# Tail of the last MLP: final w2 group reordered by output tile, overlapped residual and norm sums, regrouped output stores

A Trainium2 kernel in raw Bass, reviewed for correctness before it was run.

## The reference

~~~python
import jax, jax.numpy as jnp
from jax import lax
import numpy as np
D_MODEL = 2048
BATCH = 1
SEQ = 256
DEPTH = 2
N_META = 16
FNET_HEADS = 4
FNET_HEAD_DIM = D_MODEL // 8
FNET_WIDTH = FNET_HEADS * FNET_HEAD_DIM
CONV_HEADS = 4
CONV_HEAD_DIM = D_MODEL // 8
CONV_WIDTH = CONV_HEADS * CONV_HEAD_DIM
CONV_KERNEL = 31
SC_WIDTH = D_MODEL
SC_KERNEL = 3
D_FF = 4 * D_MODEL
N_EVEN = (DEPTH + 1) // 2
N_ODD = DEPTH // 2
AB_IN = FNET_WIDTH + 2 * CONV_WIDTH
AB_OUT = FNET_WIDTH + CONV_WIDTH
EPS = 1e-6
kernel_name = "hybrid_fnet_conformer_shortconv_encoder"
def rms_norm(x, g):
    xf = x.astype(jnp.float32)
    y = xf * lax.rsqrt(jnp.mean(xf * xf, axis=-1, keepdims=True) + EPS)
    return (y * g.astype(jnp.float32)).astype(x.dtype)
def depthwise_conv_centred(h, w):
    k = w.shape[0]
    pad = (k - 1) // 2
    return lax.conv_general_dilated(
        h, w[:, None, :].astype(h.dtype), window_strides=(1,),
        padding=[(pad, pad)], dimension_numbers=("NWC", "WIO", "NWC"),
        feature_group_count=h.shape[-1])
def fourier_mix(u):
    f = jnp.fft.fft2(u.astype(jnp.float32), axes=(1, 3), norm="ortho")
    return jnp.real(f).astype(u.dtype)
def conformer_conv(v, conv_w, conv_b, ln_g, ln_b):
    a, gate = jnp.split(v, 2, axis=-1)
    h = a * jax.nn.sigmoid(gate)
    h = depthwise_conv_centred(h, conv_w) + conv_b.astype(h.dtype)
    b_, l_, _ = h.shape
    hg = h.reshape(b_, l_, CONV_HEADS, CONV_HEAD_DIM).astype(jnp.float32)
    mu = jnp.mean(hg, axis=-1, keepdims=True)
    var = jnp.mean(jnp.square(hg - mu), axis=-1, keepdims=True)
    hg = ((hg - mu) * lax.rsqrt(var + EPS)).reshape(b_, l_, CONV_WIDTH)
    hg = hg * ln_g.astype(jnp.float32) + ln_b.astype(jnp.float32)
    return jax.nn.silu(hg).astype(v.dtype)
def even_mixer(xn, w_in, w_out, conv_w, conv_b, ln_g, ln_b):
    b_, l_, _ = xn.shape
    proj = xn @ w_in
    u = proj[..., :FNET_WIDTH]
    v = proj[..., FNET_WIDTH:]
    ya = fourier_mix(u.reshape(b_, l_, FNET_HEADS, FNET_HEAD_DIM)).reshape(b_, l_, FNET_WIDTH)
    yb = conformer_conv(v, conv_w, conv_b, ln_g, ln_b)
    return jnp.concatenate([ya, yb], axis=-1) @ w_out
def odd_mixer(xn, w_in, conv_w, w_out):
    gb, gc, hin = jnp.split(xn @ w_in, 3, axis=-1)
    y = gb * depthwise_conv_centred(gc * hin, conv_w)
    return y @ w_out
def sq_relu_mlp(xn, w1, w2):
    return jnp.square(jax.nn.relu(xn @ w1)) @ w2
def setup_inputs(seed: int = 0) -> dict:
    key = jax.random.key(seed)
    ks = jax.random.split(key, 20)
    nrm = jax.random.normal
    f32 = jnp.float32
    d = D_MODEL
    return {
        "x": nrm(ks[0], (BATCH, SEQ, d), f32),
        "meta_tokens": nrm(ks[1], (N_META, d), f32),
        "norm_mix_g": 1.0 + 0.02 * nrm(ks[2], (DEPTH, d), f32),
        "norm_mlp_g": 1.0 + 0.02 * nrm(ks[3], (DEPTH, d), f32),
        "norm_final_g": 1.0 + 0.02 * nrm(ks[4], (d,), f32),
        "ab_w_in": nrm(ks[5], (N_EVEN, d, AB_IN), f32) * d ** -0.5,
        "ab_w_out": nrm(ks[6], (N_EVEN, AB_OUT, d), f32) * AB_OUT ** -0.5,
        "ab_conv_w": nrm(ks[7], (N_EVEN, CONV_KERNEL, CONV_WIDTH), f32) * CONV_KERNEL ** -0.5,
        "ab_conv_b": 0.01 * nrm(ks[8], (N_EVEN, CONV_WIDTH), f32),
        "ab_ln_g": 1.0 + 0.02 * nrm(ks[9], (N_EVEN, CONV_WIDTH), f32),
        "ab_ln_b": 0.01 * nrm(ks[10], (N_EVEN, CONV_WIDTH), f32),
        "c_w_in": nrm(ks[11], (N_ODD, d, 3 * SC_WIDTH), f32) * d ** -0.5,
        "c_conv_w": nrm(ks[12], (N_ODD, SC_KERNEL, SC_WIDTH), f32) * SC_KERNEL ** -0.5,
        "c_w_out": nrm(ks[13], (N_ODD, SC_WIDTH, d), f32) * SC_WIDTH ** -0.5,
        "mlp_w1": nrm(ks[14], (DEPTH, d, D_FF), f32) * d ** -0.5,
        "mlp_w2": nrm(ks[15], (DEPTH, D_FF, d), f32) * D_FF ** -0.5,
    }
def reference(x, meta_tokens, norm_mix_g, norm_mlp_g, norm_final_g,
              ab_w_in, ab_w_out, ab_conv_w, ab_conv_b, ab_ln_g, ab_ln_b,
              c_w_in, c_conv_w, c_w_out, mlp_w1, mlp_w2):
    b_ = x.shape[0]
    meta = jnp.broadcast_to(meta_tokens[None].astype(x.dtype), (b_, N_META, D_MODEL))
    h = jnp.concatenate([meta, x], axis=1)
    for layer in range(DEPTH):
        hn = rms_norm(h, norm_mix_g[layer])
        i = layer // 2
        if layer % 2 == 0:
            h = h + even_mixer(hn, ab_w_in[i], ab_w_out[i], ab_conv_w[i],
                               ab_conv_b[i], ab_ln_g[i], ab_ln_b[i])
        else:
            h = h + odd_mixer(hn, c_w_in[i], c_conv_w[i], c_w_out[i])
        h = h + sq_relu_mlp(rms_norm(h, norm_mlp_g[layer]), mlp_w1[layer], mlp_w2[layer])
    h = rms_norm(h, norm_final_g)
    return h[:, N_META:, :]
_drawn_inputs = setup_inputs
def setup_inputs(seed=0):
    import zlib
    import numpy as np
    out = dict(_drawn_inputs(seed))
    spreads = {}
    factors = {'norm_final_g': 8.161,
     'ab_conv_b': 6.285,
     'ab_ln_g': 4.769,
     'ab_ln_b': 26.333,
     'norm_mlp_g': 4.056}
    for name, (base, spread) in spreads.items():
        noise = np.random.default_rng([zlib.crc32(name.encode()), seed]).standard_normal(out[name].shape)
        drawn = base * np.exp(spread * noise) if base else spread * noise
        out[name] = __import__('jax').numpy.asarray(drawn.astype(out[name].dtype))
    for name, factor in factors.items():
        out[name] = (out[name] * factor).astype(out[name].dtype)
    return out
~~~

## The kernel before

This version passed the check below.

Parts that the change does not touch are left out, as marked.

~~~python
from contextlib import ExitStack
import numpy as np
import concourse.bass as bass
from concourse import mybir
F32 = mybir.dt.float32
F32R = mybir.dt.float32r
ALU = mybir.AluOpType
ACT = mybir.ActivationFunctionType
P = 128
D = 2048
META, SEQ = 16, 256
L = META + SEQ
DFF = 4 * D
KT = D // P
HEADS, HEAD_DIM = 4, D // 8
TAPS, PAD = 31, 15
CONV_TILES = HEADS * HEAD_DIM // P
EPS = 1e-6
COLS = 512
M = COLS // P
CHUNK_K = 4
SLAB_K = 2
SLABS = KT // SLAB_K
RAW = 4
RING = 4
# ... lines 26 to 30 left out
S_IN, S_OUT_A, S_OUT_B, S_MLP0 = 0, 48, 72, 80
S_C_IN, S_C_OUT, S_MLP1, S_END = 336, 432, 464, 720
CHUNKS = S_END // 2
QUARTERS = 4
GQ, SQ = 8, 64
C_GAIN = 0
C_CONV = C_GAIN + 5 * KT
C_BIAS = C_CONV + CONV_TILES * TAPS
C_LNG = C_BIAS + CONV_TILES
C_LNB = C_LNG + CONV_TILES
C_SHORT = C_LNB + CONV_TILES
C_END = C_SHORT + KT * 3
TOK = 96
HALF_DFT = HEAD_DIM // 2 + 1
TOK_AT = (0, TOK, L - TOK)
def trunk(nc, weights, x, params, dft_ch, dft_seq, out):
    with ExitStack() as ctx:
        def sb(name, shape, dt=F32):
            return ctx.enter_context(nc.sbuf_tensor(name, shape, dt))
        def sem(name):
            return ctx.enter_context(nc.semaphore(name))
        h = sb("h", [P, KT, L])
        xs = sb("xs", [P, 2 * KT * L], F32R)
        hid = sb("hid", [P, 2, KT, L], F32R)
        raw = sb("raw", [P, RAW, CHUNK_K * COLS])
# ... lines 56 to 79 left out
        banks = ctx.enter_context(nc.psum_tensor("banks", [P, 2 * M, COLS], F32))
# ... lines 81 to 143 left out
        block = ctx.enter_context(nc.Block())
        def psum(parity, n, at=0):
            return banks[:, M * parity:M * parity + M, at:at + n]
        def tiles(t, g, lo):
            return t[:, M * g:M * g + M, lo:L]
        def over(tok, n_tiles, lo=0):
            return tok[:, lo:L].unsqueeze(1).broadcast_to([P, n_tiles, L - lo])
        def ch_bank(hd):
# ... lines 152 to 154 left out
        def seq_psum(hd):
            return banks[:, seq_bank(hd):seq_bank(hd) + 2, 0:N1]
        def gain(norm, tile):
            return par[:, C_GAIN + norm * KT + tile:C_GAIN + norm * KT + tile + 1]
        @block.sync
        def _(sp):
            def load_chunk(n, slot, refill):
                if refill:
                    sp.wait_ge(low_ready, (n - RAW + 1) * 2)
                src = weights[n, :, :] if isinstance(n, int) else weights[bass.ds(n, 1), :, :]
                if not isinstance(n, int):
                    src = src.rearrange("a p c -> p (a c)")
                sp.dma_start(raw[:, slot, :], src).then_inc(raw_landed[slot], 16)
            half = CHUNK_K * COLS // 2
            sp.dma_start(h[:, 0:2, :], x[:, 0:2, :]).then_inc(x_first, 16)
            sp.dma_start(raw[:, 0, 0:half], weights[0, :, 0:half]).then_inc(first_landed, 16)
            sp.dma_start(h[:, 2:M, :], x[:, 2:M, :]).then_inc(x_landed[0], 16)
            sp.dma_start(raw[:, 0, half:], weights[0, :, half:]).then_inc(raw_landed[0], 16)
            for n in range(1, RAW):
                sp.dma_start(h[:, M * n:M * n + M, :], x[:, M * n:M * n + M, :]).then_inc(x_landed[n], 16)
                load_chunk(n, n, False)
            with sp.Fori(1, CHUNKS // RAW) as r:
                for slot in range(RAW):
                    load_chunk(r * RAW + slot, slot, True)
            for n in range(KT // 2):
                sp.wait_ge(normed, 2 * n + 2)
                sp.dma_start(out[:, 2 * n:2 * n + 2, :], h[:, 2 * n:2 * n + 2, FROM2:]).then_inc(stored, 16)
            sp.wait_ge(stored, 16 * (KT // 2))
        @block.gpsimd
        def _(pool):
            pool.memset(eps[:, :], EPS).then_inc(consts_set, 1)
            pool.memset(ones[:, :], 1.0).then_inc(consts_set, 1)
            pool.memset(conv_in[:, :, 0:PAD], 0.0).then_inc(consts_set, 1)
            pool.memset(conv_in[:, :, PAD + L:], 0.0).then_inc(consts_set, 1)
            pool.wait_ge(x_landed[2], 16)
            pool.dma_start(par[:, C_CONV:], params[:, C_CONV:]).then_inc(par_landed, 16)
            pool.dma_start(raw_ch, dft_ch).then_inc(ch_landed, 16)
            pool.dma_start(raw_seq, dft_seq).then_inc(seq_landed, 16)
            def sum_squares(norm, lo, quarters=KT // M):
                per_norm = KT // M - 1
                for q in range(1, quarters if norm else 3):
                    pool.wait_ge(squared, norm * (KT // M) + q + 1)
                    if q > 1:
                        pool.wait_ge(summed, norm * per_norm + q - 1)
                    pool.tensor_tensor(ssum[:, :, lo:], ssum[:, :, lo:], sq4[:, :, lo:],
                                       ALU.add).then_inc(summed, 1)
                if norm == 0:
                    return
                pool.wait_ge(summed, norm * per_norm + quarters - 1)
                pool.tensor_tensor(ssum[:, 0:2, lo:], ssum[:, 0:2, lo:], ssum[:, 2:4, lo:],
                                   ALU.add).then_inc(ssum_ready, 1)
                pool.wait_ge(ssum_ready, 2 * norm + 1)
                pool.tensor_tensor(ssum[:, 0, lo:], ssum[:, 0, lo:], ssum[:, 1, lo:],
                                   ALU.add).then_inc(ssum_ready, 1)
            def fold(dst, src, wait, count, done):
                pool.wait_ge(wait, count)
                pool.tensor_tensor(dst, src[0], src[1], ALU.add).then_inc(done, 1)
            sum_squares(0, 0)
            pool.wait_ge(total_ready, 1)
            def head_sum(hd):
                fold(ssum[:, hd, FROM1:], [conv[:, 2 * hd + i, FROM1:] for i in range(2)],
# ... lines 216 to 233 left out
        def _(pe):
            def product(dst, w, v, start, stop):
                pe.matmul(dst, w[0], v[0], start=start, stop=False)
                pe.matmul(dst, w[0], v[1], start=False, stop=False)
                return pe.matmul(dst, w[1], v[0], start=False, stop=stop)
            def wide_product(bank, w, v, start, stop):
                n = v[0].shape[-1]
                pe.matmul(bank[:, 0:2 * n].rearrange("p (s n) -> p s n", s=2), w[0], v[1],
                          start=start, stop=False)
                return pe.matmul(bank[:, 0:n], w[1], v[0], start=False, stop=stop)
            def group(slab0, index, parity, moving, lo, n_slabs=SLABS, tile0=0, ready=None, side=None,
                      ring0=0):
                if not isinstance(index, int) or index >= 2:
                    pe.wait_ge(banks_free, index - 1)
                for s in range(n_slabs):
                    pe.wait_ge(low_ready, slab0 + (s + 1))
                    if ready:
                        ready(s)
                    for m in range(M):
                        for t in range(SLAB_K):
# ... lines 254 to 262 left out
                            else:
                                last = product(banks[:, M * parity + m, 0:L - lo], w,
                                               (moving[:, 0, k, lo:L], moving[:, 1, k, lo:L]),
                                               start, stop)
                    last.then_inc(slab_used, 1)
                    if side and s in side:
                        side[s]()
            def x_tiles(norm):
                return lambda s: pe.wait_ge(x_ready, norm * SLABS + s + 1)
            def norm_total(norm, lo):
                def run():
                    pe.wait_ge(ssum_ready, 2 * norm + 2)
                    if norm:
                        pe.wait_ge(banks_free, (G_IN, G_MLP0, G_C_IN, G_MLP1)[norm])
                    pe.matmul(banks[:, M, 0:L - lo], ones[:, :], ssum[:, 0, lo:],
                              start=True, stop=True).then_inc(total_ready, 1)
                return run
            def final_total():
                pe.wait_ge(ssum_ready, 2 * 4 + 2)
                pe.wait_ge(banks_free, G_END - 1)
                pe.matmul(banks[:, 0, 0:N2], ones[:, :], ssum[:, 0, FROM2:], start=True, stop=False)
                for m in range(M):
                    pe.wait_ge(tail_sq, m + 1)
                    last = pe.matmul(banks[:, 0, 0:N2], ones[:, :], sq4[:, m, FROM2:],
                                     start=False, stop=m == M - 1)
                last.then_inc(total_ready, 1)
            def x_phase(slab0, index0, pairs, norm, lo):
                group(slab0, index0, 0, xs4, lo, ready=x_tiles(norm), side={6: norm_total(norm, lo)})
                pe.wait_ge(root_ready, norm + 1)
                group(slab0 + SLABS, index0 + 1, 1, xs4, lo)
                if pairs > 1:
                    with pe.Fori(1, pairs) as i:
                        for par_ in range(2):
                            group(i * (2 * SLABS) + (slab0 + SLABS * par_), i * 2 + (index0 + par_),
                                  par_, xs4, lo)
            def hid_phase(slab0, index0, pairs, lo, ready):
                with pe.Fori(0, pairs) as i:
                    for par_ in range(2):
                        group(i * (2 * SLABS) + (slab0 + SLABS * par_), i * 2 + (index0 + par_),
                              par_, hid, lo, ready=ready)
            def mlp(slab0, index0, norm, lo, hid0):
                x_phase(slab0, index0, 2, norm, lo)
                hid_phase(slab0 + SQ // 2, index0 + GQ // 2, 2, lo,
                          lambda s: s % 2 == 0 and pe.wait_ge(hid_ready, hid0 + s // 2 + 1))
                with pe.Fori(1, QUARTERS) as q:
                    with pe.Fori(0, 2) as i:
                        for par_ in range(2):
                            group(q * SQ + i * (2 * SLABS) + (slab0 + SLABS * par_),
                                  q * GQ + i * 2 + (index0 + par_), par_, xs4, lo)
                    with pe.Fori(0, 2) as i:
                        for par_ in range(2):
                            group(q * SQ + i * (2 * SLABS) + (slab0 + SQ // 2 + SLABS * par_),
                                  q * GQ + i * 2 + (index0 + GQ // 2 + par_), par_, hid, lo,
                                  ready=lambda s: s % 2 == 0 and pe.wait_ge(
                                      hid_ready, q * 4 + (hid0 + s // 2 + 1)))
            def channel_dft(hd):
                pe.wait_ge(u_ready, hd // 2 + 1)
                if hd == 0:
                    pe.wait_ge(ln_centred, 2)
                if hd == 1:
                    pe.wait_ge(banks_free, G_OUT_A)
                for t, at in enumerate(TOK_AT):
                    for k in range(2):
                        u = hid[:, :, KT // 2 + 2 * hd + k, at:at + TOK]
                        last = product(banks[0:TOK, ch_bank(hd) + t, 0:2 * HALF_DFT], (u[:, 0], u[:, 1]),
                                       (tch[:, 0, k, :], tch[:, 1, k, :]), k == 0, k == 1)
                last.then_inc(ch_done, 1)
            def sequence_dft(hd):
                pe.wait_ge(v_ready, hd + 1)
# ... lines 332 to 335 left out
                for j in range(2):
                    for f in range(2):
                        for t in range(3):
# ... lines 339 to 341 left out
                            last = product(banks[:, seq_bank(hd) + j, 0:N1], (v[:, 0], v[:, 1]),
                                           (table[:, 0], table[:, 1]), f + t == 0, f == 1 and t == 2)
                last.then_inc(seq_done, 1)
            def ln_total(hd, bank, ready, done):
                pe.wait_ge(ready, hd + 1)
                pe.matmul(banks[:, bank, 0:N1], ones[:, :], ssum[:, hd, FROM1:],
                          start=True, stop=True).then_inc(done, 1)
            def ln_totals(heads, free, bank, ready, done):
                def run():
                    if free:
                        pe.wait_ge(banks_free, free)
                    for n, hd in enumerate(heads):
                        ln_total(hd, bank + n, ready, done)
# ... lines 355 to 385 left out
                    pe.wait_ge(ln_root, 3)
                group(S_OUT_A + n_a * g, G_OUT_A + g, g % 2, hid, FROM1, n_slabs=n_a,
                      ready=mixed if g == 0 else None, side=sides[g], ring0=n_a * g)
            pe.wait_ge(ln_root, 4)
            for g in range(4):
                group(S_OUT_B + n_b * g, G_OUT_B + g, g % 2, hid, FROM1, n_slabs=n_b,
                      tile0=SLAB_K * n_a, ready=(lambda s: pe.wait_ge(yb_ready, s + 3)) if g == 0 else None,
                      ring0=n_b * g)
            mlp(S_MLP0, G_MLP0, 1, FROM1, 0)
            x_phase(S_C_IN, G_C_IN, 6, 2, FROM1)
            hid_phase(S_C_OUT, G_C_OUT, 2, FROM2,
                      lambda s: s % 2 == 0 and pe.wait_ge(gated_ready, s // 2 + 1))
            mlp(S_MLP1, G_MLP1, 3, FROM2, QUARTERS * 4)
            final_total()
        @block.scalar
        def _(act):
            def high(slab0, j):
                slab, chunk_slot = slab0 + j, (j // 2) % RAW
                if isinstance(slab, int) and slab == 0:
                    act.wait_ge(first_landed, 16)
                elif j % 2 == 0 or isinstance(slab, int) and slab == 1:
                    loads = j // (2 * RAW) + 1
                    act.wait_ge(raw_landed[chunk_slot], slab0 * (16 // (2 * RAW)) + 16 * loads)
                if not isinstance(slab, int) or slab >= RING:
                    act.wait_ge(slab_used, slab - (RING - 1))
                src = raw[:, chunk_slot, SLAB_K * COLS * (j % 2):SLAB_K * COLS * (j % 2 + 1)]
                act.activation(wh[:, j % RING, :, :], src.rearrange("p (t c) -> p t c", t=SLAB_K),
                               ACT.Copy).then_inc(high_ready, 1)
            def slabs(slab0, lo, hi):
                for j in range(lo, hi):
                    high(slab0, j)
            def split_x(norm, g, lo, residual=None):
                if residual is not None:
                    act.wait_ge(banks_free, residual)
                gained(norm, g, lo)
                square(norm, g, lo)
            def gained(norm, g, lo, first=0, end=M):
                for t in range(M * g + first, M * g + end):
                    act.activation(xs4[:, 0, t, lo:], h[:, t, lo:], ACT.Copy,
                                   scale=gain(norm, t)).then_inc(x_high, 1)
            def square(norm, g, lo):
                if g == 0 and norm:
                    act.wait_ge(total_ready, norm)
                if g > 1:
                    act.wait_ge(summed, norm * (KT // M - 1) + g - 1)
                dst = ssum if g == 0 else sq4
                act.activation(dst[:, :, lo:], tiles(h, g, lo), ACT.Square).then_inc(squared, 1)
            def norm_root(norm, lo):
                act.wait_ge(total_ready, norm + 1)
                bank = M if norm < 4 else 0
                act.activation(rstd[:, lo:], banks[:, bank, 0:L - lo], ACT.Sqrt,
                               bias=eps[:, :], scale=1.0 / D).then_inc(root_ready, 1)
            def relu_split(r, slab_end, index, parity, g, lo):
                if lo == FROM2:
                    act.wait_ge(slab_used, slab_end)
                    act.activation(act4[:, :, lo:], psum(parity, N2, N2), ACT.Copy).then_inc(low_half, 1)
                    act.wait_ge(joined, r - 4 * QUARTERS + 1)
                else:
                    act.wait_ge(banks_free, index + 1)
                act.activation(sq4[:, :, lo:], act4[:, :, lo:], ACT.Square).then_inc(relu_sq, 1)
                act.wait_ge(relu_sq, r + 1)
                act.activation(tiles(hid[:, 0], g, lo), sq4[:, :, lo:], ACT.Copy).then_inc(relu_high, 1)
            def glu(g):
                act.wait_ge(banks_free, g + 1)
                act.activation(sq4[:, 0:2, :], act4[:, 2:4, :], ACT.Sigmoid).then_inc(glu_sig, 1)
            def split_channel_table():
                act.wait_ge(ch_landed, 16)
                act.activation(tch[:, 0, :, :], raw_ch, ACT.Copy).then_inc(table_high, 1)
            def split_sequence_table():
                act.wait_ge(seq_landed, 16)
                act.activation(tseq[:, 0, :, 0:2, :], raw_seq, ACT.Copy).then_inc(table_high, 1)
                act.activation(tseq[:, 0, :, 2, :], raw_seq[:, :, 1, :], ACT.Copy, scale=-1.0).then_inc(table_high, 1)
            def first_taps(pair):
# ... lines 459 to 500 left out
            E = RING
            EARLY = 2
# ... lines 503 to 559 left out
            slabs(S_OUT_A, 24, 25)
            ln_roots(3, 1)
            act.activation(warm[:, 4:5], eps[:, :], ACT.Silu)
            ln_silu(2)
            ln_silu(3)
            split_yb(2)
            slabs(S_OUT_A, 25, 26)
            split_yb(3)
            slabs(S_OUT_A, 26, 30)
            split_x(1, 0, FROM1, G_OUT_B + 1)
            slabs(S_OUT_A, 30, 32)
            split_x(1, 1, FROM1, G_OUT_B + 2)
            def mlp(slab0, norm, lo, index0, r0, next_norm, next_lo):
                def quarter(q, first=False, last=False):
                    s0, r = q * SQ + slab0, q * 4 + r0
                    for g in range(GQ):
                        if g == 0 and first and norm == 1:
                            slabs(s0, 0, 2)
                            split_x(norm, 2, lo, index0 - 1)
                            slabs(s0, 2, E)
                        else:
                            slabs(s0, SLABS * g + (EARLY if g == 1 and first else 0), SLABS * g + E)
                        if g == 0 and first:
                            split_x(norm, 3, lo, index0)
                        if 1 <= g <= 4:
                            relu_split(r + (g - 1), s0 + SLABS * g, q * GQ + (index0 + g - 1),
                                       (g - 1) % 2, g - 1, lo)
                        if g > 4 and last:
                            if next_norm < 4:
                                split_x(next_norm, g - 5, next_lo, index0 + 3 * GQ + g)
                            else:
                                act.wait_ge(banks_free, index0 + 3 * GQ + g)
                                square(4, g - 5, next_lo)
                                act.wait_ge(squared, 4 * (KT // M) + g - 4)
                                for t in range(M * (g - 5), M * (g - 4)):
                                    act.activation(h[:, t, next_lo:], h[:, t, next_lo:], ACT.Copy,
                                                   scale=gain(4, t)).then_inc(scaled, 1)
                        slabs(s0, SLABS * g + E, SLABS * g + SLABS)
                        if g == 0 and first:
                            slabs(s0, SLABS, SLABS + EARLY)
                            norm_root(norm, lo)
                quarter(0, first=True)
                with act.Fori(1, QUARTERS - 1) as q:
                    quarter(q)
                quarter(QUARTERS - 1, last=True)
            mlp(S_MLP0, 1, FROM1, G_MLP0, 0, 2, FROM1)
            def gated_three(i, first=False):
                for k in range(3):
                    s0 = i * (3 * SLABS) + (S_C_IN + SLABS * k)
                    slabs(s0, EARLY if k == 1 and first else 0, E)
# ... lines 610 to 618 left out
            def split_gated_at(j):
                split_gated(j)
            for i in range(4):
                gated_three(i, first=(i == 0))
            for g in range(4):
                slabs(S_C_OUT + SLABS * g, 0, E)
                if g == 0:
                    split_gated(3)
                else:
                    split_x(3, g - 1, FROM2, G_C_OUT + g)
                slabs(S_C_OUT + SLABS * g, E, SLABS)
            mlp(S_MLP1, 3, FROM2, G_MLP1, 4 * QUARTERS, 4, FROM2)
            for m in range(M):
                if m == 0:
                    act.wait_ge(summed, 4 * (KT // M - 1) + 2)
                act.wait_ge(joined, 4 * QUARTERS + m // 2 + 1)
                act.activation(sq4[:, m, FROM2:], h[:, KT - M + m, FROM2:], ACT.Square).then_inc(tail_sq, 1)
            norm_root(4, FROM2)
        @block.vector
        def _(dve):
            def low(slab, j):
                dve.wait_ge(high_ready, slab + 1)
                src = raw[:, (j // 2) % RAW, SLAB_K * COLS * (j % 2):SLAB_K * COLS * (j % 2 + 1)]
                dve.tensor_tensor(wl[:, j % RING, :, :], src.rearrange("p (t c) -> p t c", t=SLAB_K),
                                  wh[:, j % RING, :, :].bitcast(F32), ALU.subtract).then_inc(low_ready, 1)
            def slabs(slab0, lo, hi):
                for j in range(lo, hi):
                    low(slab0 + j, j)
            def split_x(norm, g, lo, first=0, end=M):
                for t in range(M * g + first, M * g + end):
                    dve.wait_ge(x_high, norm * KT + t + 1)
                    last = dve.scalar_tensor_tensor(xs4[:, 1, t, lo:], h[:, t, lo:], gain(norm, t),
                                                    xs4[:, 0, t, lo:].bitcast(F32), ALU.mult, ALU.subtract)
                    if t % 2 == 1:
                        last.then_inc(x_ready, 1)
            def group_done(slab_end, index):
                dve.wait_ge(slab_used, slab_end)
                if not isinstance(index, int) or index > 0:
                    dve.wait_ge(banks_free, index)
            def residual(g, slab_end, index, parity, lo, nth=None):
                group_done(slab_end, index)
                if lo == FROM2:
                    dve.tensor_tensor(tiles(h, g, lo), tiles(h, g, lo), psum(parity, N2, N2),
                                      ALU.add).then_inc(halves, 1)
                    dve.wait_ge(halves, nth + 1)
                dve.tensor_tensor(tiles(h, g, lo), tiles(h, g, lo), psum(parity, L - lo),
                                  ALU.add).then_inc(banks_free, 1)
            def scale(dst, slab_end, index, lo):
                group_done(slab_end, index)
                dve.tensor_tensor(dst, psum(index % 2, L - lo), over(rstd, M, lo),
                                  ALU.mult).then_inc(banks_free, 1)
            def reciprocal(norm, lo):
                dve.wait_ge(root_ready, norm + 1)
                dve.reciprocal(rstd[:, lo:], rstd[:, lo:]).then_inc(rstd_ready, 1)
                dve.wait_ge(rstd_ready, norm + 1)
            def low_of(dst, src, high_t, wait, count, done):
                dve.wait_ge(wait, count)
                dve.tensor_tensor(dst, src, high_t.bitcast(F32), ALU.subtract).then_inc(done, 1)
            def relu_split(r, g, slab_end, index, parity, lo):
                group_done(slab_end, index)
                if lo == FROM2:
                    n = r - 4 * QUARTERS + 1
                    dve.wait_ge(low_half, n)
                    dve.tensor_tensor(act4[:, :, lo:], psum(parity, N2), act4[:, :, lo:],
                                      ALU.add).then_inc(banks_free, 1)
                    dve.wait_ge(banks_free, index + 1)
                    dve.scalar_tensor_tensor(act4[:, :, lo:], act4[:, :, lo:], 0.0, over(rstd, M, lo),
                                             ALU.max, ALU.mult).then_inc(joined, 1)
                else:
                    dve.scalar_tensor_tensor(act4[:, :, lo:], psum(parity, L - lo), 0.0, over(rstd, M, lo),
                                             ALU.max, ALU.mult).then_inc(banks_free, 1)
                low_of(tiles(hid[:, 1], g, lo), sq4[:, :, lo:], tiles(hid[:, 0], g, lo),
                       relu_high, r + 1, hid_ready)
# ... lines 692 to 761 left out
            E, EARLY = RING, 2
# ... lines 763 to 839 left out
            slabs(S_OUT_A, 25, 26)
            split_yb(3)
            slabs(S_OUT_A, 26, 27)
            residual(3, S_OUT_B, G_OUT_A + 3, 1, FROM1)
            slabs(S_OUT_A, 27, 29)
            residual(0, S_OUT_B + 2, G_OUT_B, 0, FROM1)
            slabs(S_OUT_A, 29, 30)
            split_x(1, 0, FROM1)
            slabs(S_OUT_A, 30, 31)
            residual(1, S_OUT_B + 4, G_OUT_B + 1, 1, FROM1)
            slabs(S_OUT_A, 31, 32)
            split_x(1, 1, FROM1)
            def mlp(slab0, norm, lo, index0, r0, next_norm, next_lo, prev_lo):
                def quarter(q, first=False, last=False):
                    s0, r, i0 = q * SQ + slab0, q * 4 + r0, q * GQ + index0
                    for g in range(GQ):
                        if g == 0 and first and norm == 1:
                            slabs(s0, 0, 1)
                            residual(2, s0 - 2, i0 - 2, 0, lo)
                            slabs(s0, 1, 2)
                            split_x(norm, 2, lo)
                            slabs(s0, 2, E)
                        else:
                            slabs(s0, SLABS * g + (EARLY if g == 1 and first else 0), SLABS * g + E)
                        end, index, parity = s0 + SLABS * g, i0 + (g - 1), (g - 1) % 2
                        if g == 0:
                            residual(3, end, index, parity, prev_lo if first else lo, q * 4 + 3)
                            if first:
                                split_x(norm, 3, lo)
                        elif g <= 4:
                            relu_split(r + (g - 1), g - 1, end, index, parity, lo)
                        else:
                            residual(g - 5, end, index, parity, lo, q * 4 + (g - 1))
                            if last and next_norm < 4:
                                split_x(next_norm, g - 5, next_lo)
                        slabs(s0, SLABS * g + E, SLABS * g + SLABS)
                        if g == 0 and first:
                            slabs(s0, SLABS, SLABS + EARLY)
                            reciprocal(norm, lo)
                quarter(0, first=True)
                with dve.Fori(1, QUARTERS - 1) as q:
                    quarter(q)
                quarter(QUARTERS - 1, last=True)
            mlp(S_MLP0, 1, FROM1, G_MLP0, 0, 2, FROM1, FROM1)
            def short_conv(j):
                for tap_ in range(3):
                    for i in range(M):
                        c = C_SHORT + (M * j + i) * 3 + tap_
                        n = 3 * M * j + M * tap_ + i
                        dst, src = short_out[:, i, :], short_in[:, i, tap_ + 1:tap_ + 1 + N2]
                        if tap_ == 0:
                            dve.tensor_scalar(dst, src, par[:, c:c + 1], None, ALU.mult).then_inc(short_tap, 1)
                        else:
                            dve.wait_ge(short_tap, n - M + 1)
                            dve.scalar_tensor_tensor(dst, src, par[:, c:c + 1], dst, ALU.mult,
                                                     ALU.add).then_inc(short_tap, 1)
            def gated(j, slab_end, index):
                scale(act4[:, :, FROM1:], slab_end, index, FROM1)
                dve.wait_ge(short_tap, 3 * M * (j + 1))
                dve.wait_ge(banks_free, index + 1)
                dve.tensor_tensor(short_out, short_out, act4[:, :, FROM2:], ALU.mult).then_inc(y_ready, 1)
                low_of(tiles(hid[:, 1], j, FROM2), short_out, tiles(hid[:, 0], j, FROM2),
                       y_high, j + 1, gated_ready)
            for i in range(4):
                for k in range(3):
# ... lines 905 to 915 left out
                    else:
                        scale(act4[:, :, FROM1:], s0, index, FROM1)
                        dve.wait_ge(banks_free, index + 1)
                        dve.tensor_tensor(short_in[:, :, 0:N1], act4[:, :, FROM1:], gate_c,
                                          ALU.mult).then_inc(short_ready, 1)
                    if k == 2:
                        slabs(s0, E, E + 2)
# ... lines 923 to 928 left out
                        slabs(s0, SLABS, SLABS + EARLY)
                        reciprocal(2, FROM1)
            for g in range(4):
                s0 = S_C_OUT + SLABS * g
                slabs(s0, 0, E)
                if g == 0:
                    gated(3, s0, G_C_OUT - 1)
                else:
                    residual(g - 1, s0, G_C_OUT + g - 1, (g - 1) % 2, FROM2, g - 1)
                    split_x(3, g - 1, FROM2)
                slabs(s0, E, SLABS)
            mlp(S_MLP1, 3, FROM2, G_MLP1, 4 * QUARTERS, 4, FROM2, FROM2)
            group_done(S_END, G_END - 1)
            for n in range(2):
                t = slice(KT - M + 2 * n, KT - M + 2 * n + 2)
                for at in (N2, 0):
                    if at == 0:
                        dve.wait_ge(tail_added, n + 1)
                    add = dve.tensor_tensor(h[:, t, FROM2:], h[:, t, FROM2:],
                                            banks[:, M + 2 * n:M + 2 * n + 2, at:at + N2], ALU.add)
                    add.then_inc(joined if at == 0 else tail_added, 1)
            reciprocal(4, FROM2)
            for t in range(0, KT - M, 2):
                dve.wait_ge(scaled, t + 2)
                dve.tensor_tensor(h[:, t:t + 2, FROM2:], h[:, t:t + 2, FROM2:], over(rstd, 2, FROM2),
                                  ALU.mult).then_inc(normed, 2)
            for t in range(KT - M, KT):
                dve.scalar_tensor_tensor(h[:, t, FROM2:], h[:, t, FROM2:], gain(4, t), rstd[:, FROM2:],
                                         ALU.mult, ALU.mult).then_inc(normed, 1)
def dft_tables():
    c = np.arange(HEAD_DIM)
    angle = 2 * np.pi * (np.outer(c, c[:HALF_DFT]) % HEAD_DIM) / HEAD_DIM
    ch = np.concatenate([np.cos(angle), np.sin(angle)], 1) / np.sqrt(HEAD_DIM)
    ch = ch.reshape(2, P, 2 * HALF_DFT).transpose(1, 0, 2)
    t = np.arange(L)
    angle = 2 * np.pi * (np.outer(t, t[FROM1:]) % L) / L
    seq = np.stack([np.cos(angle), -np.sin(angle)], 1) / np.sqrt(L)
    parts = []
    for n, at in enumerate(TOK_AT):
        part = seq[at:at + TOK].copy()
        if n == 2:
            part[:TOK_AT[1] + TOK - at] = 0.0
        parts.append(part)
    return ch.astype(np.float32), np.stack(parts, 1).astype(np.float32)
def chunked(w, k0, k1, cols):
    part = np.concatenate([w[k0:k1, a:b] for a, b in cols], 1)
    n = (k1 - k0) // (P * CHUNK_K)
    return part.reshape(n, CHUNK_K, P, COLS).transpose(0, 2, 1, 3).reshape(n, P, CHUNK_K * COLS)
def weight_chunks(ab_w_in, ab_w_out, c_w_in, c_w_out, mlp_w1, mlp_w2):
    def span(n, at=0):
        return [(at + COLS * n, at + COLS * n + COLS)]
    def mlp(w1, w2):
        for q in range(QUARTERS):
            for g in range(4):
# ... lines 983 to 992 left out
    rows = np.arange(D).reshape(-1, 2, P)
    rows[:HEADS, 1] = rows[:HEADS, 1, ::-1]
    w_out = ab_w_out[0][rows.reshape(-1)]
    for k in ((0, half * 3 // 2), (half * 3 // 2, D)):
        for g in range(4):
            out.append(chunked(w_out, *k, span(g)))
    out += mlp(mlp_w1[0], mlp_w2[0])
    for j in range(4):
        out += [chunked(c_w_in[0], 0, D, span(j, at)) for at in (D, 2 * D, 0)]
    for g in range(4):
        out.append(chunked(c_w_out[0], 0, D, span(g)))
    out += mlp(mlp_w1[1], mlp_w2[1])
    return np.concatenate(out)
def packed_params(norms, conv_w, conv_b, ln_g, ln_b, short_w):
    cols = [n.reshape(KT, P).T for n in norms]
    cols.append(conv_w.reshape(TAPS, CONV_TILES, P).transpose(2, 1, 0).reshape(P, -1))
    cols += [v.reshape(CONV_TILES, P).T for v in (conv_b, ln_g, ln_b)]
    cols.append(short_w.reshape(3, KT, P).transpose(2, 1, 0).reshape(P, -1))
    return np.concatenate(cols, 1)
def kernel(**inputs):
    import concourse.bacc as bacc
    from concourse.bass_utils import run_bass_kernel_spmd
    a = {k: np.asarray(v) for k, v in inputs.items()}
    tokens = np.concatenate([a["meta_tokens"], a["x"][0]], 0)
    ch, seq = dft_tables()
# ... lines 1018 to 1028 left out
    aps = {n: nc.dram_tensor(n, v.shape, F32, kind="ExternalInput").ap() for n, v in arrays.items()}
    out = nc.dram_tensor("out", (P, KT, SEQ), F32, kind="ExternalOutput").ap()
# ... lines 1031 to 1035 left out
~~~

## The change

The last weight group of the second MLP is packed so that each pair of slabs finishes one 128-row output tile, where before all four tiles finished together on the last slab. VectorE can then add each finished tile to the residual, and ScalarE can square it, while TensorE works on the next one. The sum of squares for the final norm builds up in a free PSUM bank between these slabs. The closing scale and store run over larger tile runs, with one store issued from the ScalarE queue, to shorten the end of the kernel.

~~~diff
--- before.py
+++ after.py
@@ -39,8 +39,10 @@
 C_LNG = C_BIAS + CONV_TILES
 C_LNB = C_LNG + CONV_TILES
 C_SHORT = C_LNB + CONV_TILES
 C_END = C_SHORT + KT * 3
+FINAL_TILES = ((0, 4), (4, 8), (8, 12), (12, 15), (15, 16))
+LAST_STORES = ((12, 15),)
 TOK = 96
 HALF_DFT = HEAD_DIM // 2 + 1
 TOK_AT = (0, TOK, L - TOK)
 def trunk(nc, weights, x, params, dft_ch, dft_seq, out):
@@ -175,12 +177,14 @@
                 load_chunk(n, n, False)
             with sp.Fori(1, CHUNKS // RAW) as r:
                 for slot in range(RAW):
                     load_chunk(r * RAW + slot, slot, True)
-            for n in range(KT // 2):
-                sp.wait_ge(normed, 2 * n + 2)
-                sp.dma_start(out[:, 2 * n:2 * n + 2, :], h[:, 2 * n:2 * n + 2, FROM2:]).then_inc(stored, 16)
-            sp.wait_ge(stored, 16 * (KT // 2))
+            for t0, t1 in FINAL_TILES:
+                if (t0, t1) in LAST_STORES:
+                    continue
+                sp.wait_ge(normed, t1)
+                sp.dma_start(out[:, t0:t1, :], h[:, t0:t1, FROM2:]).then_inc(stored, 16)
+            sp.wait_ge(stored, 16 * len(FINAL_TILES))
         @block.gpsimd
         def _(pool):
             pool.memset(eps[:, :], EPS).then_inc(consts_set, 1)
             pool.memset(ones[:, :], 1.0).then_inc(consts_set, 1)
@@ -276,17 +280,32 @@
                         pe.wait_ge(banks_free, (G_IN, G_MLP0, G_C_IN, G_MLP1)[norm])
                     pe.matmul(banks[:, M, 0:L - lo], ones[:, :], ssum[:, 0, lo:],
                               start=True, stop=True).then_inc(total_ready, 1)
                 return run
-            def final_total():
-                pe.wait_ge(ssum_ready, 2 * 4 + 2)
-                pe.wait_ge(banks_free, G_END - 1)
-                pe.matmul(banks[:, 0, 0:N2], ones[:, :], ssum[:, 0, FROM2:], start=True, stop=False)
-                for m in range(M):
-                    pe.wait_ge(tail_sq, m + 1)
-                    last = pe.matmul(banks[:, 0, 0:N2], ones[:, :], sq4[:, m, FROM2:],
-                                     start=False, stop=m == M - 1)
-                last.then_inc(total_ready, 1)
+            def tail_total(m):
+                pe.wait_ge(tail_sq, m + 1)
+                return pe.matmul(banks[:, 0, 0:N2], ones[:, :], sq4[:, m, FROM2:], start=m == 0, stop=m == M - 1)
+            def last_group():
+                pe.wait_ge(banks_free, G_END - 2)
+                for s in range(SLABS):
+                    pe.wait_ge(low_ready, S_END - SLABS + s + 1)
+                    m, slot = s // 2, s % RING
+                    for i in range(KT // 2):
+                        k = KT // 2 * (s % 2) + i
+                        t, cols = i // M, slice(P * (i % M), P * (i % M) + P)
+                        last = wide_product(banks[:, M + m, :], (wh[:, slot, t, cols], wl[:, slot, t, cols]),
+                                            (hid[:, 0, k, FROM2:], hid[:, :, k, FROM2:]), k == 0, k == KT - 1)
+                    last.then_inc(slab_used, 1)
+                    if s == 3:
+                        pe.wait_ge(banks_free, G_END - 1)
+                        tail_total(0)
+                    elif s == 5:
+                        pe.wait_ge(ssum_ready, 2 * 4 + 2)
+                        pe.matmul(banks[:, 0, 0:N2], ones[:, :], ssum[:, 0, FROM2:], start=False, stop=False)
+                        tail_total(1)
+                    elif s == 7:
+                        tail_total(2)
+                tail_total(M - 1).then_inc(total_ready, 1)
             def x_phase(slab0, index0, pairs, norm, lo):
                 group(slab0, index0, 0, xs4, lo, ready=x_tiles(norm), side={6: norm_total(norm, lo)})
                 pe.wait_ge(root_ready, norm + 1)
                 group(slab0 + SLABS, index0 + 1, 1, xs4, lo)
@@ -299,13 +318,13 @@
                 with pe.Fori(0, pairs) as i:
                     for par_ in range(2):
                         group(i * (2 * SLABS) + (slab0 + SLABS * par_), i * 2 + (index0 + par_),
                               par_, hid, lo, ready=ready)
-            def mlp(slab0, index0, norm, lo, hid0):
+            def mlp(slab0, index0, norm, lo, hid0, final=False):
                 x_phase(slab0, index0, 2, norm, lo)
                 hid_phase(slab0 + SQ // 2, index0 + GQ // 2, 2, lo,
                           lambda s: s % 2 == 0 and pe.wait_ge(hid_ready, hid0 + s // 2 + 1))
-                with pe.Fori(1, QUARTERS) as q:
+                with pe.Fori(1, QUARTERS - 1 if final else QUARTERS) as q:
                     with pe.Fori(0, 2) as i:
                         for par_ in range(2):
                             group(q * SQ + i * (2 * SLABS) + (slab0 + SLABS * par_),
                                   q * GQ + i * 2 + (index0 + par_), par_, xs4, lo)
@@ -314,8 +333,19 @@
                             group(q * SQ + i * (2 * SLABS) + (slab0 + SQ // 2 + SLABS * par_),
                                   q * GQ + i * 2 + (index0 + GQ // 2 + par_), par_, hid, lo,
                                   ready=lambda s: s % 2 == 0 and pe.wait_ge(
                                       hid_ready, q * 4 + (hid0 + s // 2 + 1)))
+                if final:
+                    q = QUARTERS - 1
+                    with pe.Fori(0, 2) as i:
+                        for par_ in range(2):
+                            group(i * (2 * SLABS) + (q * SQ + slab0 + SLABS * par_),
+                                  i * 2 + (q * GQ + index0 + par_), par_, xs4, lo)
+                    for g in range(3):
+                        group(q * SQ + slab0 + SQ // 2 + SLABS * g, q * GQ + index0 + GQ // 2 + g, g % 2,
+                              hid, lo, ready=lambda s: s % 2 == 0 and pe.wait_ge(
+                                  hid_ready, q * 4 + hid0 + s // 2 + 1))
+                    last_group()
             def channel_dft(hd):
                 pe.wait_ge(u_ready, hd // 2 + 1)
                 if hd == 0:
                     pe.wait_ge(ln_centred, 2)
@@ -394,10 +424,9 @@
             mlp(S_MLP0, G_MLP0, 1, FROM1, 0)
             x_phase(S_C_IN, G_C_IN, 6, 2, FROM1)
             hid_phase(S_C_OUT, G_C_OUT, 2, FROM2,
                       lambda s: s % 2 == 0 and pe.wait_ge(gated_ready, s // 2 + 1))
-            mlp(S_MLP1, G_MLP1, 3, FROM2, QUARTERS * 4)
-            final_total()
+            mlp(S_MLP1, G_MLP1, 3, FROM2, QUARTERS * 4, final=True)
         @block.scalar
         def _(act):
             def high(slab0, j):
                 slab, chunk_slot = slab0 + j, (j // 2) % RAW
@@ -568,8 +597,17 @@
             slabs(S_OUT_A, 26, 30)
             split_x(1, 0, FROM1, G_OUT_B + 1)
             slabs(S_OUT_A, 30, 32)
             split_x(1, 1, FROM1, G_OUT_B + 2)
+            def tail_square(m):
+                t = KT - M + m
+                if m == 0:
+                    act.wait_ge(summed, 4 * (KT // M - 1) + 2)
+                act.wait_ge(joined, 4 * QUARTERS + m + 1)
+                act.activation(sq4[:, m, FROM2:], h[:, t, FROM2:], ACT.Square).then_inc(tail_sq, 1)
+                if m < M - 1:
+                    act.wait_ge(tail_sq, m + 1)
+                    act.activation(h[:, t, FROM2:], h[:, t, FROM2:], ACT.Copy, scale=gain(4, t)).then_inc(scaled, 1)
             def mlp(slab0, norm, lo, index0, r0, next_norm, next_lo):
                 def quarter(q, first=False, last=False):
                     s0, r = q * SQ + slab0, q * 4 + r0
                     for g in range(GQ):
@@ -593,9 +631,14 @@
                                 act.wait_ge(squared, 4 * (KT // M) + g - 4)
                                 for t in range(M * (g - 5), M * (g - 4)):
                                     act.activation(h[:, t, next_lo:], h[:, t, next_lo:], ACT.Copy,
                                                    scale=gain(4, t)).then_inc(scaled, 1)
-                        slabs(s0, SLABS * g + E, SLABS * g + SLABS)
+                        if g == GQ - 1 and last and next_norm == 4:
+                            slabs(s0, SLABS * g + E, SLABS * g + SLABS - 1)
+                            tail_square(0)
+                            slabs(s0, SLABS * g + SLABS - 1, SLABS * g + SLABS)
+                        else:
+                            slabs(s0, SLABS * g + E, SLABS * g + SLABS)
                         if g == 0 and first:
                             slabs(s0, SLABS, SLABS + EARLY)
                             norm_root(norm, lo)
                 quarter(0, first=True)
@@ -627,14 +670,14 @@
                 else:
                     split_x(3, g - 1, FROM2, G_C_OUT + g)
                 slabs(S_C_OUT + SLABS * g, E, SLABS)
             mlp(S_MLP1, 3, FROM2, G_MLP1, 4 * QUARTERS, 4, FROM2)
-            for m in range(M):
-                if m == 0:
-                    act.wait_ge(summed, 4 * (KT // M - 1) + 2)
-                act.wait_ge(joined, 4 * QUARTERS + m // 2 + 1)
-                act.activation(sq4[:, m, FROM2:], h[:, KT - M + m, FROM2:], ACT.Square).then_inc(tail_sq, 1)
+            for m in range(1, M):
+                tail_square(m)
             norm_root(4, FROM2)
+            for t0, t1 in LAST_STORES:
+                act.wait_ge(normed, t1)
+                act.dma_start(out[:, t0:t1, :], h[:, t0:t1, FROM2:]).then_inc(stored, 16)
         @block.vector
         def _(dve):
             def low(slab, j):
                 dve.wait_ge(high_ready, slab + 1)
@@ -848,8 +891,16 @@
             slabs(S_OUT_A, 30, 31)
             residual(1, S_OUT_B + 4, G_OUT_B + 1, 1, FROM1)
             slabs(S_OUT_A, 31, 32)
             split_x(1, 1, FROM1)
+            def tail_add(m):
+                t = KT - M + m
+                group_done(S_END - SLABS + 2 * m + 2, G_END - 1)
+                dve.tensor_tensor(h[:, t, FROM2:], h[:, t, FROM2:], banks[:, M + m, N2:2 * N2],
+                                  ALU.add).then_inc(tail_added, 1)
+                dve.wait_ge(tail_added, m + 1)
+                dve.tensor_tensor(h[:, t, FROM2:], h[:, t, FROM2:], banks[:, M + m, 0:N2],
+                                  ALU.add).then_inc(joined, 1)
             def mlp(slab0, norm, lo, index0, r0, next_norm, next_lo, prev_lo):
                 def quarter(q, first=False, last=False):
                     s0, r, i0 = q * SQ + slab0, q * 4 + r0, q * GQ + index0
                     for g in range(GQ):
@@ -871,9 +922,15 @@
                         else:
                             residual(g - 5, end, index, parity, lo, q * 4 + (g - 1))
                             if last and next_norm < 4:
                                 split_x(next_norm, g - 5, next_lo)
-                        slabs(s0, SLABS * g + E, SLABS * g + SLABS)
+                        if g == GQ - 1 and last and next_norm == 4:
+                            slabs(s0, SLABS * g + E, SLABS * g + E + 2)
+                            tail_add(0)
+                            slabs(s0, SLABS * g + E + 2, SLABS * g + SLABS)
+                            tail_add(1)
+                        else:
+                            slabs(s0, SLABS * g + E, SLABS * g + SLABS)
                         if g == 0 and first:
                             slabs(s0, SLABS, SLABS + EARLY)
                             reciprocal(norm, lo)
                 quarter(0, first=True)
@@ -937,25 +994,18 @@
                     residual(g - 1, s0, G_C_OUT + g - 1, (g - 1) % 2, FROM2, g - 1)
                     split_x(3, g - 1, FROM2)
                 slabs(s0, E, SLABS)
             mlp(S_MLP1, 3, FROM2, G_MLP1, 4 * QUARTERS, 4, FROM2, FROM2)
-            group_done(S_END, G_END - 1)
-            for n in range(2):
-                t = slice(KT - M + 2 * n, KT - M + 2 * n + 2)
-                for at in (N2, 0):
-                    if at == 0:
-                        dve.wait_ge(tail_added, n + 1)
-                    add = dve.tensor_tensor(h[:, t, FROM2:], h[:, t, FROM2:],
-                                            banks[:, M + 2 * n:M + 2 * n + 2, at:at + N2], ALU.add)
-                    add.then_inc(joined if at == 0 else tail_added, 1)
+            tail_add(2)
+            tail_add(3)
             reciprocal(4, FROM2)
-            for t in range(0, KT - M, 2):
-                dve.wait_ge(scaled, t + 2)
-                dve.tensor_tensor(h[:, t:t + 2, FROM2:], h[:, t:t + 2, FROM2:], over(rstd, 2, FROM2),
-                                  ALU.mult).then_inc(normed, 2)
-            for t in range(KT - M, KT):
-                dve.scalar_tensor_tensor(h[:, t, FROM2:], h[:, t, FROM2:], gain(4, t), rstd[:, FROM2:],
-                                         ALU.mult, ALU.mult).then_inc(normed, 1)
+            for t0, t1 in FINAL_TILES[:-1]:
+                dve.wait_ge(scaled, t1)
+                dve.tensor_tensor(h[:, t0:t1, FROM2:], h[:, t0:t1, FROM2:], over(rstd, t1 - t0, FROM2),
+                                  ALU.mult).then_inc(normed, t1 - t0)
+            t = KT - 1
+            dve.scalar_tensor_tensor(h[:, t, FROM2:], h[:, t, FROM2:], gain(4, t), rstd[:, FROM2:],
+                                     ALU.mult, ALU.mult).then_inc(normed, 1)
 def dft_tables():
     c = np.arange(HEAD_DIM)
     angle = 2 * np.pi * (np.outer(c, c[:HALF_DFT]) % HEAD_DIM) / HEAD_DIM
     ch = np.concatenate([np.cos(angle), np.sin(angle)], 1) / np.sqrt(HEAD_DIM)
@@ -1001,8 +1051,10 @@
         out += [chunked(c_w_in[0], 0, D, span(j, at)) for at in (D, 2 * D, 0)]
     for g in range(4):
         out.append(chunked(c_w_out[0], 0, D, span(g)))
     out += mlp(mlp_w1[1], mlp_w2[1])
+    last = mlp_w2[1][DFF - D:, D - COLS:].reshape(KT, P, M, P).transpose(2, 1, 0, 3)
+    out[-1] = last.reshape(M, P, CHUNK_K * COLS)
     return np.concatenate(out)
 def packed_params(norms, conv_w, conv_b, ln_g, ln_b, short_w):
     cols = [n.reshape(KT, P).T for n in norms]
     cols.append(conv_w.reshape(TAPS, CONV_TILES, P).transpose(2, 1, 0).reshape(P, -1))
~~~

## The check

The check is the build for the chip, then a run in the instruction-level simulator with its race detector on. The run must end, and the outputs must be finite and agree with the reference within bounds. The ways it can end:

A. it passes
B. a data race: two accesses to the same memory (SBUF, PSUM or DRAM) that nothing orders, a PSUM bank conflict among them
C. a semaphore race: a wait that different increments can meet, or an increment or clear that is not ordered with a wait and can change what the wait sees
D. deadlock or hang: instructions wait on each other for ever, whether the build finds the cycle, the simulator stops, or the run times out
E. NaN or inf turns up in an output or on the way
F. wrong values: finite, but they differ from the reference by more than the check allows
G. a read of memory that was never written or still holds another tile's data, or an access out of bounds
H. the build refuses the kernel: no space, an operand or instruction that the hardware rules do not allow, or a check of the builder such as low-precision accumulation
I. the chip stops the program with an error

## The review, before the run

**Deadlock around the interleaved tail (highest risk).** Write the last group's slabs as s = 0..7, global slabs 712..719.

- PE runs s = 0..3. These lows come from VectorE's `slabs(s0, SLABS * g, SLABS * g + E)`, before anything new. PE raises `slab_used` for s = 3 before it waits on `tail_sq`.
- ScalarE: highs s = 4, 5, 6 need `slab_used` for s = 0, 1, 2. Then `tail_square(0)` needs `joined` 17 and `summed` 14. High s = 7 needs only s = 3 used, which is already signalled.
- VectorE: lows 4, 5, then `tail_add(0)` (needs 714, s = 1 used), then lows 6, 7, then `tail_add(1)` (716, s = 3 used). Low 6 needs high 6, which ScalarE issues before `tail_square(0)`.
- PE after s = 5 waits for `tail_sq` 2. That needs `joined` 18 from `tail_add(1)`, then low 7, high 7 and s = 3. Nothing there needs s = 6.
- `tail_add(2)` needs 718 (s = 5) and `tail_add(3)` needs 720 (s = 7). Both are signalled before PE waits for their squares.

No cycle exists.

**Semaphore counts.**
- `joined`: 16 from the second MLP's `relu_split`, then one per `tail_add`. The waits are 17..20.
- `summed` 14 is the same condition as before, and is met by Pool after `squared` 19. ScalarE issues that third square earlier in g = 7.
- `scaled`: 12 plus tiles 12, 13, 14 gives 15. The waits are 4, 8, 12, 15.
- `normed`: increments 4, 4, 4, 3, 1. SP waits 4, 8, 12, 16 and ScalarE waits 15.
- `stored`: four SP stores plus one ScalarE store give 80, which is `16 * len(FINAL_TILES)`. Only the full total satisfies the wait, so the shared semaphore is unambiguous.
- `total_ready` gets its fifth increment from `tail_total(M - 1)`.
- PE loops: `Fori(1, QUARTERS - 1)`, then the unrolled q = 3 with four w1 groups, three w2 groups and `last_group`. No group is lost or repeated; g = 3 would start at slab 712.

**PSUM.**
- Banks 4..7 are reused after `pe.wait_ge(banks_free, G_END - 2)`, the same rule as `group`.
- Bank 0 belongs to group G_END-2. PE waits for `banks_free` G_END-1 before `start=m == 0`.
- The ssum matmul and later squares use `start=False` in bank 0. The tile products in between open only banks 4..7. The Trainium skill's PSUM page says a first matmul clears bits over its own bank and written quadrants, so the bank 0 sum survives.
- `tail_add(m)` reads bank 4+m after s = 2m+1, when PE has moved to another bank.
- ScalarE reads bank 0 only after `total_ready`.

**SBUF reuse.**
- `sq4[:, 0]` is overwritten only after Pool's last read (`summed` 14). PE reads each slice after `tail_sq`.
- The in-place gain on tiles 12..14 follows its own square through `act.wait_ge(tail_sq, m + 1)`. VectorE rewrites them after `scaled` 15.
- Tile 15 is squared before VectorE's closing write, through `tail_sq`, `total_ready` and `root_ready`.
- The two adds in `tail_add` are separated by `tail_added`. The earlier write of that tile is covered by `banks_free`.
- Weight slots are `s % RING`, and 712 is divisible by 4.

**Layout.** `reshape(KT, P, M, P).transpose(2, 1, 0, 3)` gives chunk m, partition p, then k*128 + c. Each 2048-column chunk is two slabs of eight k tiles. PE uses `k = KT // 2 * (s % 2) + i`, `t = i // M` and column block `i % M`, which matches. Columns `D - COLS + 128*m` map to tile 12+m. The replacement is (4, 128, 2048), the same size as `chunked` returns for one group.

**Numerics.** These are the same three split products in the same k order. `wide_product` leaves high×low in the second half, and `tail_add` adds both halves. Squares precede the gain, and tile 15 gets its gain in the last instruction.

**Stores.** Tiles 12..14 leave on the ScalarE queue, the rest on SP. The regions are disjoint and cover all 16 tiles.

**Least trusted place.** `out[-1]` relies on the hidden body of the host `mlp` emitting one array per group, with quarter 3's w2 group 3 last. The slab numbering and the old tail both agree with that.

Chances: A 90, B 3, C 2, D 2, E 0.5, F 1.5, G 0.3, H 0.5, I 0.2.

Forecast: A.

## The result

The version passed the check. It also gave the right result on a Trainium2 chip.

## Why

The pass covers the whole kernel. The reasons below come from reading the code. None of the slips named was run.

**Interleaved waits on three engines.** Write the last eight slabs as s = 0..7, so that `slab_used` reaches 713..720. In PE order, `last.then_inc(slab_used, 1)` stands before each tail wait. The wait for `tail_sq` 1 stands after s = 3. It needs `tail_add(0)`, whose wait is `S_END - SLABS + 2 * m + 2` = 714, raised at s = 1. The wait for `tail_sq` 2 stands after s = 5. It needs `tail_add(1)` at 716, raised at s = 3.

In ScalarE order, high 7 stands after `tail_square(0)` and before `tail_square(1)`. In VectorE order, low 7 stands before `tail_add(1)`. If ScalarE had `tail_square(1)` before high 7, ScalarE would wait there for `joined` 18. VectorE would be at low 7, ahead of `tail_add(1)`, waiting for high 7. Neither could move. Likewise, `tail_total(1)` after s = 2 would make PE wait for an add that needs 716, which PE itself raises only at s = 3.

**Tile-wise completion.** Finishing a tile after two slabs is sound only if the host packs weights that way. `reshape(KT, P, M, P).transpose(2, 1, 0, 3)` puts one output tile with all sixteen k tiles in each chunk. PE reads them back with `k = KT // 2 * (s % 2) + i` and `t, cols = i // M, slice(P * (i % M), P * (i % M) + P)`. Had the host kept the old order, the products would have paired wrong weight rows with the activations, giving finite wrong values.

The finer adds also needed finer waits. The old square waited on `m // 2 + 1`. The new one waits on `4 * QUARTERS + m + 1`. Keeping the old form would have let the square of tile 13 start after `joined` 17, when only tile 12 was finished.

**The sum in bank 0.** The tile products go to banks 4..7 and the norm sum to bank 0. The old code opened that sum with the `ssum` matmul. Now `start=m == 0` opens it with tile 12's square, and the `ssum` matmul has `start=False`. The Trainium skill's page "PSUM — Partial Sum Buffer" says a starting matmul clears the status bits of its bank and written quadrants and overwrites the elements it writes. Leaving `start=True` on `ssum` would therefore have dropped tile 12's squares. Before the first write, `pe.wait_ge(banks_free, G_END - 1)` orders PE behind the residual that reads bank 0.

**Bank reads beside PE writes.** When `tail_add(m)` reads bank `M + m`, both of that tile's slabs are counted in `slab_used`. PE then writes only later tile banks or bank 0.

**Gain and normalisation.** Tiles 12..14 are squared, then multiplied in place after `act.wait_ge(tail_sq, m + 1)`. `if m < M - 1` leaves tile 15 alone, and its closing `scalar_tensor_tensor` applies its gain. Without that guard, tile 15 would have the gain twice. `scaled` ends at 15, and the last wide multiply waits for 15.

**Stores.** `normed` grows by 4, 4, 4, 3, 1. ScalarE waits for 15 before it sends tiles 12..14, and SP waits for 16 before tile 15. Five stores add 80 to `stored`, the value SP waits for. Leaving the ScalarE store out while keeping `16 * len(FINAL_TILES)` would have left SP waiting at 64.

**Not settled.** The printed code leaves out part of the host `mlp` and the end of the Pool program. That `out[-1]` replaces the right entry, and that Pool folds three squares for the last norm, rests on the pass. No timing is shown, so whether the tail became shorter is open.

## On a chip

A simulator pass does not by itself show that the two store queues complete as modelled: the Trainium skill's page "DMA: Bandwidth & Descriptors" says the increments of several transfers can mix and only a full count means the data landed, and here SP's wait on `stored` is for the full 80. The reported chip run gave the right result, which covers that run. Nothing shown speaks of repeated runs or speed.

## The review in hindsight

The forecast was right. The deciding step was the trace of the last eight slabs with real numbers: "`tail_add(0)` (needs 714, s = 1 used)" and "Low 6 needs high 6, which ScalarE issues before `tail_square(0)`". That settled the risk the review ranked highest, a cycle among PE, ScalarE and VectorE. The check of `start=m == 0` against `start=False` on `ssum`, and the index match between host packing and PE, closed two ways to wrong values.

One small gap remains. The deadlock trace follows PE's wait for `tail_sq` 2 after s = 5 but does not follow `pe.wait_ge(ssum_ready, 2 * 4 + 2)` at the same place. That wait depends on Pool, which needs the three squares that ScalarE issues in g = 5, 6 and 7 before the last highs. In the printed code this closes it too, apart from Pool's left-out call. The review rightly put its least trust in `out[-1]`, whose surroundings are partly left out.

## What to carry to other kernels

When work that finished in one block is split to finish piece by piece, recheck every wait that counted the block: each consumer needs the count of its own piece, and the data layout must really complete the pieces in that order. Place each new wait in its engine's instruction order, and check that whatever it needs is signalled by instructions ahead of any wait that depends on it. If an accumulation is reordered, move the start flag to the new first matmul and keep other open groups that have a start flag of their own in other banks or quadrants.
